# A change to a kernel

A Trainium2 kernel in raw Bass. Each change is traced through the code before it is run; then its result is given, and at the end why.

## The inputs

From the reference program:

~~~python
D_MODEL = 1024
BATCH = 1
SEQ = 1024
DEPTH = 1
SSM_WIDTH = D_MODEL // 2
SSM_GROUP = 16
SSM_GROUPS = SSM_WIDTH // SSM_GROUP
SSM_STATE = 64
N_HEADS = 8
HEAD_DIM = 64
ATTN_WIDTH = N_HEADS * HEAD_DIM
KV_DIM = HEAD_DIM
IDX_HEADS = 4
IDX_DIM = 64
INDEX_TOPK = 256
Q_BLOCK = 128
N_BRANCH = 2
D_FF = -(-8 * D_MODEL // (3 * 256)) * 256
RMS_EPS = 1e-6
DT_MIN = 1e-3
DT_MAX = 1e-1
IN_SIZES = (SSM_WIDTH, ATTN_WIDTH, KV_DIM, KV_DIM, IDX_HEADS * IDX_DIM, IDX_DIM, IDX_HEADS, N_BRANCH * D_MODEL)
IN_COLS = sum(IN_SIZES)
IN_SPLITS = tuple(int(s) for s in np.cumsum(IN_SIZES)[:-1])
DEPTH_2 = 2
SSD_HEAD_DIM = 64
SSD_WIDTH = D_MODEL
SSD_HEADS = SSD_WIDTH // SSD_HEAD_DIM
SSD_GROUPS = 4
SSD_STATE = 128
SSD_CONV = 4
SSD_CHUNK = 128
SSD_CONV_CH = SSD_WIDTH + 2 * SSD_GROUPS * SSD_STATE
DA_QK_DIM = 64
DA_V_DIM = 128
DA_HEADS = D_MODEL // DA_V_DIM
DA_QK_WIDTH = DA_HEADS * 2 * DA_QK_DIM
DA_WIDTH = DA_HEADS * DA_V_DIM
REL_BUCKETS = 32
REL_MAX_DIST = 128
def setup_inputs(seed=0):
    out = dict(first_inputs(seed))
    for name, value in second_inputs(seed + 1).items():
        if name != "x":
            out[name + "_2"] = value
    return out
def setup_inputs(seed=0):
    import zlib
    import numpy as np
    out = dict(_drawn_inputs(seed))
    spreads = {}
    factors = {'norm1_g': 3.127,
     'A_re': 8.0,
     'B_re': 3.105,
     'B_im': 3.172,
     'C_re': 3.15,
     'C_im': 3.205,
     'b_glu': 8.0,
     'q_norm_g': 8.0,
     'k_norm_g': 8.0,
     'idx_k_norm_g': 6.019}
    for name, (base, spread) in spreads.items():
        noise = np.random.default_rng([zlib.crc32(name.encode()), seed]).standard_normal(out[name].shape)
        drawn = base * np.exp(spread * noise) if base else spread * noise
        out[name] = __import__('jax').numpy.asarray(drawn.astype(out[name].dtype))
    for name, factor in factors.items():
        out[name] = (out[name] * factor).astype(out[name].dtype)
    return out
~~~

## The kernel

This version passes the check below. Parts that the changes do not touch are left out, as marked.

~~~python
from contextlib import ExitStack
import numpy as np
import concourse.bass as bass
from concourse import mybir
from concourse.alu_op_type import AluOpType as ALU
F32 = mybir.dt.float32
F32R = mybir.dt.float32r
U32 = mybir.dt.uint32
ACT = mybir.ActivationFunctionType
AX = mybir.AxisListType
P = 128
L = 1024
D = 1024
TT = L // P
KD = D // P
NC = 512
EPS = 1e-6
DMA = 16
HUGE = 1e30
class Place:
    left = []
    def __init__(self, nc, tag):
        self.nc, self.tag, self.ctx, self.signals, self.numbers = nc, tag, ExitStack(), ExitStack(), []
        self.cleared = []
    def __enter__(self):
        self.ctx.__enter__()
        return self
    def __exit__(self, *a):
        for place in self.cleared:
            place.signals.close()
        if self.numbers and a[0] is None:
            Place.left.append(self)
        return self.ctx.__exit__(*a)
    def close(self):
        self.__exit__(None, None, None)
    def clear_left(self, eng):
        numbers = sorted(n for place in Place.left for n in place.numbers)
        runs = []
        for n in numbers:
            if runs and runs[-1][1] == n:
                runs[-1][1] = n + 1
            else:
                runs.append([n, n + 1])
        for first, end in runs:
            eng.sem_clear(range(first, end))
        self.cleared, Place.left = self.cleared + Place.left, []
    def sb(self, name, shape, dt=F32, side="left"):
        return self.ctx.enter_context(self.nc.sbuf_tensor(f"{self.tag}_{name}", shape, dt, side=side))
    def ps(self, name, shape, dt=F32):
        return self.ctx.enter_context(self.nc.psum_tensor(f"{self.tag}_{name}", shape, dt))
    def sem(self, name):
        sem = self.signals.enter_context(self.nc.semaphore(f"{self.tag}_{name}"))
        self.numbers.append(sem.num)
        return sem
    def store_sem(self, name):
        return self.nc.alloc_semaphore(f"{self.tag}_{name}")
class Link:
    def __init__(self, eng, sem):
        self.eng, self.sem, self.base, self.n = eng, sem, 0, 0
# ... lines 60 to 74 left out
def split_product(pe, out, lhs, rhs, steps, start=True, stop=True, skip=False):
    n = len(steps) * len(PASSES)
    i = 0
    for k in steps:
        for p, q in PASSES:
            mm = pe.matmul(out, lhs(p, k), rhs(q, k), start=start and i == 0, stop=stop and i == n - 1, skip_group_check=skip)
            i += 1
    return mm
# ... lines 83 to 104 left out
class FirstChunk:
# ... lines 106 to 108 left out
        self.loads, self.cols = loads, cols
        assert sum(src.shape[1] for src in loads) == cols
    def load(self, eng, sem):
        at = 0
        for src in self.loads:
            n = src.shape[1]
            eng.dma_start(self.raw[:, :, at:at + n], src.rearrange("(k p) n -> p k n", p=P)).then_inc(sem, DMA)
            at += n
class FirstItems:
    def __init__(self, nc, tag, AT, W, n=2, room=None, shared=None):
        self.n, self.AT, self.W = n, AT, W
        self.spare_sa, self.spare_sw = [], []
        self.place = pl = Place(nc, tag).__enter__()
# ... lines 122 to 133 left out
        self.split = pl.sem("item_split")
    def load(self, eng):
        for i in range(self.n):
            eng.dma_start(self.a[:, i, :], self.AT[i * P:(i + 1) * P, 0:NC]).then_inc(self.loaded[i], DMA)
            eng.dma_start(self.w[:, i, :], self.W[i * P:(i + 1) * P, :]).then_inc(self.loaded[i], DMA)
    def round(self, act):
        for i in range(self.n):
            act.wait_ge(self.loaded[i], 2 * DMA)
            act.activation(self.sa[i][:, 0, :], self.a[:, i, :], ACT.Copy)
            act.activation(self.sw[i][:, 0, :], self.w[:, i, :], ACT.Copy).then_inc(self.rounded, 1)
    def subtract(self, dve):
        for i in range(self.n):
            dve.wait_ge(self.rounded, i + 1)
            dve.tensor_tensor(self.sa[i][:, 1, :], self.a[:, i, :], self.sa[i][:, 0, :].bitcast(F32), ALU.subtract)
            dve.tensor_tensor(self.sw[i][:, 1, :], self.w[:, i, :], self.sw[i][:, 0, :].bitcast(F32),
                              ALU.subtract).then_inc(self.split, 1)
    def close(self):
        self.place.close()
# ... lines 152 to 157 stand in the diff
        self.sa = [flat[:, i * D:(i + 1) * D].rearrange("p (a n) -> p a n", a=2) for i in range(n)]
        self.sw = [flat[:, (n + i) * D:(n + i + 1) * D].rearrange("p (a n) -> p a n", a=2) for i in range(n)]
        self.loaded = [place.sem(f"item_loaded{i}") for i in range(n)]
        self.rounded = place.sem("item_rounded")
        self.split = place.sem("item_split")
    def load(self, eng):
# ... lines 164 to 176 stand in the diff
                              ALU.subtract).then_inc(self.split, 1)
    def close(self):
        self.place.close()
def tiles_of(flat, n=None):
    n = flat.shape[1] // NC if n is None else n
    return [flat[:, i * NC:(i + 1) * NC] for i in range(n)]
PARTS = 4
KQ = KD // PARTS
HT = TT // 2
# ... lines 186 to 195 left out
class SevenProducts:
# ... lines 197 to 204 left out
        self.sa, self.sw = begun.sa + self.more_sa, begun.sw + self.more_sw
# ... lines 206 to 213 left out
        self.loads, self.order = loads, product_order(chunks)
    def feature(self, p, k):
        return self.y[:, p * HT:(p + 1) * HT, k * P:(k + 1) * P]
    def weights(self, c):
        return self.raw if c % 2 == 0 else self.second if c == 1 else self.third
# ... lines 219 to 229 left out
    def load(self, eng, sem):
        for u, src in enumerate(self.loads):
            eng.dma_start(self.raw[:, :, u * P:(u + 1) * P], src.rearrange("(k p) n -> p k n", p=P)).then_inc(sem, DMA)
# ... lines 233 to 342 left out
S_GROUPS, S_CH, S_N = 32, 16, 64
S_J = S_GROUPS // 2
# ... lines 345 to 366 left out
        self.loads = 2
    def load(self, eng):
        n = 3 * S_J
        eng.dma_start(self.small[:, 0:3, :], self.src[:, 0:n].rearrange("p (a j) -> p a j", a=3)).then_inc(self.loaded, DMA)
        eng.dma_start(self.BC[:, :, :, :], self.src[:, n:].rearrange("p (a j c) -> p a j c", a=4, c=S_CH)).then_inc(self.loaded, DMA)
    def cmul(self, eng, ln, o, a, b, shape, neg=False, at0=0):
# ... lines 373 to 387 left out
def first_projection(nc, tag, XT, segments, pre, ss, kept):
    G, B = 8, 4
# ... lines 390 to 394 left out
    N = len(chunks) * G
# ... lines 396 to 403 left out
        acc = pl.ps("acc", [P, B, NC])
        w_ld = pl.sem("w_loaded")
        rounded = pl.sem("w_rounded")
        split = pl.sem("w_split")
        out_st = [pl.sem(f"out_stored{b}") for b in range(B)]
        summed = pl.sem("group_summed")
# ... lines 410 to 422 left out
                def load(c):
                    seg, col, width = chunks[c]
                    if c >= 2:
                        sp.wait_ge(split, c - 1)
                    sp.dma_start(raw[:, :, :width], seg[0].rearrange("(k p) n -> p k n", p=P)[:, :, col:col + width]).then_inc(w_ld, DMA)
# ... lines 428 to 588 left out
                    ss.cmul(pool, link, (Wn[:, 0, :, s, :], Wn[:, 1, :, s, :]), (cB[:, 0, :, :], cB[:, 1, :, :]),
                            [wide_of(q) for q in pw(S_T - 1 - s)], shape, at0=ss.half)
# ... lines 591 to 597 stand in the diff
    N = NP * KP
    NS, R = 4, 8
    final = XT is None
    F0 = begun.n
    items = [(name, k) for name in REDUCED for k in range(KP)]
    place = {item: i for i, item in enumerate(items)}
    early_at, sums_at, late_at, last_at = {}, {}, {}, {}
    for k in range(KP):
        early_at.setdefault(F0 + 4 + (3 * k) // 2, []).append(k)
        sums_at.setdefault(F0 + 6 + (3 * k) // 2, []).append(k)
        late_at[place["P5", k] + R] = k
        last_at[place["P3", k] - 3] = k
    part_at = {place["P2", 0]: (0, 0), place["P6", 0]: (0, 1), place["P5", 0]: (1, 1), place["P7", 0]: (1, 0)}
# ... lines 611 to 619 stand in the diff
        st = pl.sb("st", [P, 6, TT])
# ... lines 621 to 625 left out
        if spare is None:
# ... lines 627 to 640 stand in the diff
        g_ld = pl.sem("gain_loaded")
# ... lines 642 to 645 left out
        split = pl.sem("item_split")
        used = pl.sem("item_used")
        summed = pl.sem("product_tile_summed")
# ... lines 649 to 665 left out
        def rows(k, second):
# ... lines 667 to 669 left out
        def weights(name, k):
            if name in ("P1", "P2"):
                return W[rows(k, name == "P2"), 0:NC]
            if name == "P3":
                return W[rows(k, 1), NC:D]
            q = MADE.index(name)
            return TW[k * P:(k + 1) * P, q * NC:(q + 1) * NC]
# ... lines 677 to 681 left out
        def wait_loaded(eng, j):
            eng.wait_ge(item_ld[(j - F0) % R], sum(loads[j % R if j % R >= F0 else j % R + R:j + 1:R]) * DMA)
# ... lines 684 to 695 left out
        with nc.Block(no_gpsimd_drain=True) as block:
            @block.sync
            def _(sp):
                sp.wait_ge(begun.split, F0)
                def load(j, dst, src):
                    sp.dma_start(dst, src).then_inc(item_ld[(j - F0) % R], DMA)
                waits = list(after)
                def load_tokens(j, dst, k, second, late):
                    while waits and waits[0][0] <= second * KP + k:
                        sp.wait_ge(*waits.pop(0)[1:])
                    load(j, dst, tokens(k, second, late))
                whole = res.rearrange("(t p) n -> p t n", p=P)
                for j in range(F0, N):
                    name, k = items[j]
                    if j >= F0 + R:
                        wait_split(sp, *items[j - R])
                    if j == place["P6", 0]:
# ... lines 713 to 721 stand in the diff
                        load_tokens(j, ring_a[(j - F0) % R], k, 1, 1)
                    for q in early_at.get(j, []):
                        load_tokens(j, RA3[q], q, 0, 1)
                        load_tokens(j, RA2[q], q, 1, 1)
                    if j in late_at:
                        load_tokens(j, RA2[late_at[j]], late_at[j], 1, 0)
                    if j in part_at:
                        t, n = part_at[j]
                        for _, stored, value in waits:
                            sp.wait_ge(stored, value)
# ... lines 732 to 739 left out
                    if not final and j == place["P4", 6]:
                        sp.wait_ge(s4, KP)
# ... lines 742 to 748 stand in the diff
                    else:
# ... lines 750 to 758 left out
                    if k < KP - 1:
                        mm.then_inc(used, 1)
# ... lines 761 to 773 left out
            def _(act):
# ... lines 775 to 783 left out
                def upper(p, k):
                    act.wait_ge(turned, p * KD + k + 1)
                    act.activation(XT[:, 0, k, p * NC:(p + 1) * NC], bank(k), ACT.Copy,
                                   scale=gc[:, k:k + 1]).then_inc(hi, 1)
# ... lines 788 to 794 stand in the diff
                            act.wait_ge(s4, k + 1)
                        if i >= NS:
                            wait_used(act, i - NS)
                        act.activation(sa[i % NS][:, 0, :], a, ACT.Copy)
                        act.activation(sw[i % NS][:, 0, :], w, ACT.Copy).then_inc(rounded, 1)
                    if not final and name == "P4" and k >= KP - PARTS:
                        q = k - (KP - PARTS)
                        if q == 0:
                            act.wait_ge(pre_ld, len(pre.loads) * DMA)
                        at = slice(q * KQ, (q + 1) * KQ)
                        act.activation(pre.ws[:, 0, at, :], pre.raw[:, at, :], ACT.Copy).then_inc(pre_hi, 1)
# ... lines 806 to 823 left out
            def _(dve):
# ... lines 825 to 865 left out
                def lower(p, k):
# ... lines 867 to 927 left out
def reduce_tokens_seven(nc, tag, AT, W, res, out, g, begun, turns, X7, W_next):
    K = W.shape[0]
    KT = K // P
    N = 2 * KT
    NS = 3
    F0 = begun.n
    with Place(nc, tag) as pl:
        a, w = begun.a, begun.w
        sa, sw = X7.sa, X7.sw
# ... lines 937 to 939 left out
        acc = pl.ps("acc", [P, HT, 2, NC])
# ... lines 941 to 947 left out
        used = pl.sem("item_used")
        summed = pl.sem("tile_summed")
# ... lines 950 to 959 left out
        early = pl.sem("first_half_moved")
# ... lines 961 to 1171 left out
    R = X7.RING
# ... lines 1173 to 1181 left out
        room = [X7.y[:, 3 + 2 * s:5 + 2 * s, :].rearrange("p a n -> p (a n)").rearrange("p (a n) -> p a n", a=4) for s in range(2)]
# ... lines 1183 to 1185 left out
        acc = pl.ps("acc", [P, 2, 3, NC])
# ... lines 1187 to 1194 left out
        split = pl.sem("operand_split")
        summed = pl.sem("product_summed")
# ... lines 1197 to 1443 left out
def merge_branches(nc, tag, ysT, yaT, Ws, Wa, gT, mT, begun, first_raw, ahead):
    KS = 4
    G = 2 * KD
# ... lines 1447 to 1453 left out
        acc = pl.ps("acc", [P, 4, 2, NC])
        raw_ld = ahead + [pl.sem(f"raw_loaded{i}") for i in range(2 * KS - 1, 4 * KS)]
        rounded = pl.sem("operand_rounded")
        split = pl.sem("operand_split")
        g_ld = [pl.sem(f"gates_loaded{s}") for s in range(2)]
        first = pl.sem("first_branch_summed")
        summed = pl.sem("group_summed")
# ... lines 1461 to 1539 left out
A_H, A_D = 8, 64
I_H = 4
# ... lines 1542 to 1548 left out
    R = WI0 + I_H - Q0
# ... lines 1550 to 1559 left out
        acc = pl.ps("acc", [P, B, NC])
# ... lines 1561 to 1570 left out
        stored = pl.sem("features_stored")
# ... lines 1572 to 1710 left out
def masks_and_gates(nc, tag, F, wi, M, XT, Wg, gT, constants):
    FIRST = TOPK // P
    CW, G, B = 2 * P, 4, 4
    chunks = Wg.shape[1] // CW
    blocks = list(range(FIRST, TT))
    NB = len(blocks)
    ON_ACT = (NB - 2, NB - 1)
# ... lines 1718 to 1734 left out
        acc = pl.ps("acc", [P, 2, 2, NC])
# ... lines 1736 to 1743 left out
        used = pl.sem("relu_used")
# ... lines 1745 to 1748 left out
        masked = pl.sem("blocks_masked")
# ... lines 1750 to 1756 left out
        split = pl.sem("w_split")
        summed = pl.sem("group_summed")
# ... lines 1759 to 1771 left out
                def load(c):
                    sp.dma_start(w[:, c % 2, :, :], Wv[:, :, c * CW:(c + 1) * CW]).then_inc(w_ld[c % 2], DMA)
# ... lines 1774 to 1946 left out
def attend_and_scan(nc, tag, F, V, M, ident, yT, p1, prm, kept, ysT, W_ssm, ahead):
    PAIRS = A_H // 2
    N = 2 * TT
# ... lines 1950 to 1952 left out
    place = {}
# ... lines 1954 to 1960 left out
    with Place(nc, tag) as pl:
        X = pl.sb("X", [P, 2, 2, L], F32R)
        K = pl.sb("K", [P, 2, L], F32R)
# ... lines 1964 to 1970 left out
        pS = pl.ps("pS", [P, 2, 2, NC])
        pE = pl.ps("pE", [P, TT, P])
        pO = pl.ps("pO", [P, 2, P])
        acc = pl.ps("acc", [P, 4, P])
# ... lines 1975 to 1996 left out
        masked = pl.sem("logits_masked")
# ... lines 1998 to 2000 left out
        summed = pl.sem("values_summed")
# ... lines 2002 to 2414 left out
H2, P2, G2, N2 = 16, 64, 4, 128
X2 = H2 * P2
# ... lines 2417 to 2419 left out
D_H, D_QK, D_V = 8, 64, 128
# ... lines 2421 to 2429 left out
def even_inputs(nc, tag, XT, pre, rest, Wx, Wqk, qkT, Wdt, cw, cb, ident, bcT, xbt, rel_bias, one_hot, skew, far, lam, lam_src, mixer):
    G, B = 8, 4
    chunks = [(W, dst, func, i * NC) for W, dst, func in rest for i in range(W.shape[1] // NC)]
    NA = len(chunks) * G
# ... lines 2434 to 2436 left out
    NP = len(pairs_of)
# ... lines 2438 to 2442 left out
    R = 5
# ... lines 2444 to 2466 left out
        lower = x[:, :, :].rearrange("p a n -> p (a n)")[:, 0:B * NC].bitcast(F32R).rearrange("p (b n) -> p b n", b=B)
# ... lines 2468 to 2481 left out
        rows = bank[:, 6:8, :]
# ... lines 2483 to 2485 left out
        split = pl.sem("w_split")
        summed = pl.sem("group_summed")
# ... lines 2488 to 2987 left out
        self.early, self.xbt, self.bcT = early, xbt, bcT
        self.first_b_c = early[:, 0:2 * G2 * P].rearrange("p (g l) -> p g l", g=2 * G2)
        self.first_inputs = early[:, 2 * G2 * P:2 * G2 * P + XB2]
        self.place = pl = Place(nc, tag).__enter__()
# ... lines 2992 to 2999 left out
        self.masks = pl.sem("masks_made")
# ... lines 3001 to 3007 left out
    def load(self, sp):
        for k, src in self.parameters:
            sp.dma_start(self.hd[:, k, :], src.partition_broadcast(P)).then_inc(self.loaded, DMA)
# ... lines 3011 to 3067 left out
        self.place = pl = Place(nc, tag).__enter__()
# ... lines 3069 to 3077 left out
        ahead = self.skew[P - 1:P - 1 + P * n].rearrange("(p n) -> p n", n=n)
# ... lines 3079 to 3098 left out
def ssd_mixer(nc, tag, mixer, attention, xbt, bcT, z, norm_w, ident, yT):
    NCH = TT
    DT, EA, DS, EL, NA, A0 = range(6)
    pr, hd, tri, neg = mixer.pr, mixer.hd, mixer.tri, mixer.neg
    with Place(nc, tag) as pl:
        NS = 3
        X = [mixer.first_inputs] + [pl.sb(f"X{s}", [P, XB2]) for s in range(1, NS)]
# ... lines 3106 to 3149 left out
        tr = pl.sem("transposed")
# ... lines 3151 to 3401 left out
def bucket_one_hot():
# ... lines 3403 to 3408 left out
    bucket = np.where(rel < 0, BUCKETS, bucket)
# ... lines 3410 to 3419 stand in the diff
        S = pl.sb("S", [P, 2, 2, L])
        E = pl.sb("E", [P, 2, 2, L])
        W = pl.sb("W", [P, 2, L])
# ... lines 3423 to 3425 left out
        junk = pl.sb("junk", [P, HT, D_V])
# ... lines 3427 to 3435 stand in the diff
        sw_in = pl.sem("weight_scaled")
        b_in = pl.sem("bias_ready")
        logits_done = pl.sem("head_logits_ready")
# ... lines 3439 to 3441 left out
        masked = pl.sem("logits_biased")
# ... lines 3443 to 3447 left out
        summed = pl.sem("values_summed")
# ... lines 3449 to 3464 left out
        with nc.Block(no_gpsimd_drain=True) as block:
            @block.sync
            def _(sp):
                sp.dma_start(sw[:, :], subln.rearrange("(p o) -> p o", o=1), allow_slow_non_contiguous=True).then_inc(w_ld, DMA)
                start.load_values(sp, 1)
                start.load_gates(sp, 1)
                for h in range(2, D_H):
                    sp.wait_ge(summed, (h - 1) * TT + 2)
                    start.load_values(sp, h)
# ... lines 3474 to 3479 stand in the diff
                pool.sem_inc(yt_free, 1)
                def store(h):
                    pool.wait_ge(h_mv, (h + 1) * PIECES + 1)
                    pool.dma_start(yT[bass.ds(h * P, P), :], YT[:, :, :].rearrange("p a b -> p (a b)")).then_inc(out_st, DMA)
                    if h + 1 < D_H:
                        pool.wait_ge(out_st, (h + 1) * DMA)
                        pool.sem_inc(yt_free, 1)
                pool.memset(flip[:, :], 0.0).then_inc(zeroed, 1)
# ... lines 3488 to 3497 left out
            def _(pe):
# ... lines 3499 to 3543 left out
                def body(h, s, r, first, last):
# ... lines 3545 to 3547 left out
                    for k in range(TT):
# ... lines 3549 to 3556 left out
                            values(h, s, r, k - 1, first)
# ... lines 3558 to 3565 stand in the diff
            @block.vector
            def _(dve):
                dve.sem_inc(masked, 2)
                dve.sem_inc(comb, 2)
                dve.sem_inc(gat, 2)
                dve.wait_ge(w_ld, DMA)
                dve.tensor_scalar(sw[:, :], sw[:, :], 1.0 - LAM_INIT, None, ALU.mult).then_inc(sw_in, 1)
# ... lines 3573 to 3709 left out
R_H, R_D = 16, 128
R_W = R_H * R_D
# ... lines 3712 to 3715 left out
def level_masks():
    s = np.arange(P)[:, None]
    parts = []
    for h in HALVES:
        b, t = np.divmod(np.arange(HP), h)
        for later in (1, 0):
            q = b * 2 * h + later * h + t
# ... lines 3723 to 3729 stand in the diff
    MW = 2 * LEVELS * HP + P
    Wv = W.rearrange("(k p) n -> p k n", p=P)
# ... lines 3732 to 3747 left out
    turns = {}
# ... lines 3749 to 3756 left out
    with Place(nc, tag) as pl:
# ... lines 3758 to 3764 left out
        F = pl.sb("F", [P, 3, L])
        V = pl.sb("V", [P, 2, C, R_D])
        G = pl.sb("G", [P, 2, C, R_D])
# ... lines 3768 to 3770 left out
        KT = pl.sb("KT", [P, 2, C, R_D])
        AT = pl.sb("AT", [P, 2, C, P])
        EL = pl.sb("EL", [P, 2, C])
        ST = pl.sb("ST", [P, R_D])
        O = pl.sb("O", [P, 2, C, R_D])
# ... lines 3776 to 3785 stand in the diff
        zeroed = pl.sem("zeroed")
# ... lines 3787 to 3790 left out
        split = pl.sem("w_split")
        summed = pl.sem("group_summed")
# ... lines 3793 to 3806 left out
        tr = pl.sem("transposed")
# ... lines 3808 to 3829 left out
        def items(step, begin=None):
# ... lines 3831 to 3835 left out
        with nc.Block(no_gpsimd_drain=True) as block:
            @block.sync
            def _(sp):
                def load(o):
                    what, h = head_of(o)
                    if o >= 2:
                        sp.wait_ge(split, o - 1)
                    for i in range(2):
                        col = (2 * what + i) * R_W + h * R_D
                        sp.dma_start(raw[:, :, i * P:(i + 1) * P], Wv[:, :, col:col + P]).then_inc(w_ld, DMA)
# ... lines 3846 to 3848 left out
                sp.dma_start(mk[:, :], masks).then_inc(loaded, DMA)
# ... lines 3850 to 3852 left out
                def step(n, j):
# ... lines 3854 to 3857 left out
                    if Cs and j == 6:
                        sp.wait_ge(tm, turns["O", n - 2, 1] + 1)
                        sp.dma_start(yT[(n - 2) * P:(n - 1) * P, :], YT[:, :, :].rearrange("p c t -> p (c t)")
                                     ).then_inc(out_st, DMA)
# ... lines 3862 to 3871 stand in the diff
                def group(g):
# ... lines 3873 to 3895 left out
                def step(n, j):
# ... lines 3897 to 3921 left out
                    if B:
                        i = m * C + j
                        if j == 0:
                            pe.wait_ge(moved, 4 * ig_chunk(m) + 4)
                            pe.wait_ge(at, m * SUBS + SUBS)
                            pe.wait_ge(tm, turns["K", m, 1] + 1)
# ... lines 3928 to 3930 left out
                        if j < C - 1:
                            pe.matmul(pS[:, j % 2, 0:R_D], KT[:, sb, j, :], V[:, sb, j, :], start=True, stop=True,
                                      skip_group_check=True)
                        mm = pe.matmul(pO[:, j % 2, 0:R_D], AT[:, sb, j, :], V[:, sb, j, :], start=True, stop=j == 0)
                        if j:
# ... lines 3936 to 3941 stand in the diff
                    if A and j in (5, 6):
                        pe.wait_ge(ke, n + 1)
                        turn(("K", n, j - 5), lambda c: KE[:, c * P:(c + 1) * P])
                items(step)
            @block.vector
            def _(dve):
# ... lines 3948 to 3978 left out
                def step(n, j):
                    A, B, Cs, Pn = kind(n)
                    m, s, sb = n - 1, n % 2, 1 - n % 2
                    if Cs and j == 0:
                        dve.wait_ge(sqd, (n - 1) * C)
# ... lines 3984 to 3986 left out
                        dve.wait_ge(hi, n - 1)
# ... lines 3988 to 3994 stand in the diff
                        dve.tensor_scalar(f, f, lw[:, 3, n + 1:n + 2], lw[:, 2, n + 1:n + 2],
# ... lines 3996 to 4006 left out
                    if A and j < LEVELS:
                        h = HALVES[j]
                        dve.wait_ge(es, n * LEVELS + j + 1)
                        for e in range(2):
                            for w, x, u in ((1, Q, 1 - e), (0, KK, e)):
                                d = factors(n, j, w)[:, :, :, u, :]
                                last = dve.tensor_tensor(d, sides(x[:, s, :], h)[:, :, e, :, u, :], d, ALU.mult)
                        last.then_inc(qk, 1)
                    if A and j == 2:
                        dve.wait_ge(ex, n + 1)
                        dve.tensor_tensor(F[:, n % 3, :], Q[:, s, :], F[:, n % 3, :], ALU.mult)
                        dve.tensor_tensor(KE[:, :], KK[:, s, :], KE[:, :], ALU.mult).then_inc(ke, 1)
                    if B:
                        i = m * C + j
                        dve.wait_ge(ch, i + 1)
                        if j == 0:
                            dve.tensor_copy(ST[:, :], pS[:, 0, 0:R_D]).then_inc(su, 1)
                        elif j < C - 1:
                            dve.wait_ge(su, m * (C - 1) + j)
                            dve.scalar_tensor_tensor(ST[:, :], ST[:, :], EL[:, sb, j:j + 1], pS[:, j % 2, 0:R_D],
                                                     ALU.mult, ALU.add).then_inc(su, 1)
# ... lines 4028 to 4033 stand in the diff
                        take(n, n * SUBS + j + 1, j + 1)
                items(step, begin)
            @block.scalar
            def _(act):
# ... lines 4038 to 4060 left out
                def move(key, dst):
                    k = turns[key]
                    act.wait_ge(tr, k + 1)
                    if key[0] == "O":
                        act.activation(dst[:, 0::2, :], pK[:, 0::2, :], ACT.Copy, scale=nw[:, :])
                        act.activation(dst[:, 1::2, ::-1], pK[:, 1::2, :], ACT.Copy, scale=nw[:, :]).then_inc(tm, 1)
                    else:
                        act.activation(dst, pK[:, :, :], ACT.Copy).then_inc(tm, 1)
                def step(n, j):
                    A, B, Cs, Pn = kind(n)
                    m, s, sb = n - 1, n % 2, 1 - n % 2
                    if Cs and j == 0:
# ... lines 4073 to 4079 stand in the diff
                        act.activation(d, d, ACT.Exp).then_inc(es, 1)
                    if A and j == 0:
# ... lines 4082 to 4088 left out
                        act.activation(KE[:, :], KE[:, :], ACT.Exp).then_inc(ex, 1)
# ... lines 4090 to 4116 left out
                    if B:
                        i = m * C + j
                        act.wait_ge(om, i + 1)
                        if i >= 2:
# ... lines 4121 to 4126 stand in the diff
                pl.clear_left(pool)
                def rounded_part(o):
# ... lines 4129 to 4136 left out
                def begin():
                    pool.memset(AT[:], 0.0).then_inc(zeroed, 1)
                    pool.memset(ones[:, :], 1.0).then_inc(zeroed, 1)
                def exponents(n, j):
# ... lines 4141 to 4144 left out
                    for e in range(2):
# ... lines 4146 to 4148 left out
                        last = pool.tensor_tensor(factors(n, j, 0)[:, :, :, e, :], mid, b[:, :, :, e, :], ALU.subtract)
                    last.then_inc(ds, 1)
                def step(n, j):
# ... lines 4152 to 4155 left out
                    if A and j == 0:
                        if n:
                            pool.wait_ge(tr, turns["K", n - 1, 1] + 1)
                        for e in range(2):
                            b, edge = parity(BB[:, s, :], e), (P - 1) * (1 - e)
                            last = pool.tensor_tensor(parity(KE[:, :], e), b[:, :, edge:edge + 1].to_broadcast([P, C // 2, P]), b,
# ... lines 4162 to 4178 left out
Z_AT, XBC_AT, DT_AT = 0, X2, X2 + XB2 + G2 * N2
# ... lines 4180 to 4182 left out
def build_program(nc, a, out):
# ... lines 4184 to 4195 left out
    yT, x3 = scratch("y_even", 2 * D, L), scratch("x3", L, D)
    yhT = scratch("y_odd", R_W, L)
    TW = [scratch(f"weight_sums_{n}", a[n].shape[1] // 2, 4 * NC) for n in ("w_ffn_down", "even_w_out_2", "odd_w_out_2")]
    Place.left = []
    with ExitStack() as ctx:
        ident = ctx.enter_context(nc.sbuf_tensor("ident", [P, P], F32))
# ... lines 4202 to 4204 left out
        with ExitStack() as first:
            XT = first.enter_context(nc.sbuf_tensor("l0_XT", [P, 2, KD, L], F32R, side="right"))
            late = Place(nc, "l0s").__enter__()
            with Place(nc, "l0w") as pw:
                pre = FirstChunk(pw, NC, [w[:, 0:NC]])
# ... lines 4210 to 4215 left out
            F = merge_place.sb("F", [P, 8, L])
            with Place(nc, "att") as pa:
# ... lines 4218 to 4225 left out
                ahead = [merge_place.sem(f"raw_loaded{i}") for i in range(7)]
                attend_and_scan(nc, "aa", F, V, M, ident, yaT, p1, s5, kept, ysT, a["w_proj_ssm"][0], ahead)
        begun = FirstItems(nc, "out1_first", mT, a["w_out"][0], 1)
# ... lines 4229 to 4233 left out
                               raw_w[:3], down_place.sb("split", [P, 6 * D], F32R, side="right"))
        with Place(nc, "ffn") as pl:
# ... lines 4236 to 4240 left out
            stored, sums_stored = swiglu_up(nc, "up", X7, a["w_ffn_gate"][0], a["w_ffn_up"][0], hT, begun,
# ... lines 4242 to 4244 left out
        far = dif.sb("far", [P, D_H])
        lam = dif.sb("lam", [P, 1])
        flip = dif.sb("flip", [P, P])
        early = Place(nc, "ssd_early").__enter__()
        first_loads = early.sb("first", [P, 2 * G2 * P + XB2])
        with Place(nc, "l1_room") as pl:
            room = tiles_of(pl.sb("tiles", [P, 56 * NC]))
        with Place(nc, "l1") as pl:
            XT = pl.sb("XT", [P, 2, KD, L], F32R)
            pre = FirstChunk(pl, NC, [e[:, Z_AT:Z_AT + NC]])
            spare = out1_first.sw[0][:, :, :].rearrange("p a n -> p (a n)")[:, 0:D].rearrange("p (a n) -> p a n", a=2)
# ... lines 4256 to 4261 left out
            even_inputs(nc, "even", XT, pre, (
# ... lines 4263 to 4267 left out
                far, lam, [a[n][0] for n in ("lambda_q1_2", "lambda_k1_2", "lambda_q2_2", "lambda_k2_2")], mixer)
        out2_place = Place(nc, "out2_first").__enter__()
        raw = tiles_of(out2_place.sb("raw", [P, 6 * NC], side="right"))
        begun = FirstTiles(yT, a["even_w_out_2"][0], out2_place, raw[:3], raw[3:], out2_place.sb("split", [P, 6 * D], F32R, side="right"))
# ... lines 4272 to 4298 stand in the diff
                @block.gpsimd
                def _(pool):
                    pl.clear_left(pool)
def kernel(**inputs):
# ... lines 4303 to 4305 left out
    rows = [arrays.pop(n).reshape(S_J, P).T for n in ("A_re", "A_im")]
# ... lines 4307 to 4321 left out
~~~

## The check

Each version is built for the chip and then run in the instruction-level simulator with its race detector on. The run must end, and the outputs must be finite and agree with the reference within bounds. A version can fail by a data race, a semaphore race, a deadlock, NaN or inf, wrong values, a read of memory that it has not written, or a refusal by the build. The simulator fills memory that was never written with NaN and refuses most reads of bytes that still belong to an earlier tile.

## Change 1, to the kernel above

~~~diff
--- before.py
+++ after.py
@@ -152,6 +152,7 @@
 class FirstTiles:
     def __init__(self, AT, W, place, raw_a, raw_w, flat):
         self.n, self.AT, self.W = len(raw_a), AT, W
+        self.ahead, self.early = [], 0
         self.place, self.flat = place, flat
         self.a, self.w = raw_a, raw_w
         n = self.n
@@ -164,13 +165,27 @@
         for i in range(self.n):
             eng.dma_start(self.a[i], self.AT[i * P:(i + 1) * P, 0:NC]).then_inc(self.loaded[i], DMA)
             eng.dma_start(self.w[i], self.W[i * P:(i + 1) * P, 0:NC]).then_inc(self.loaded[i], DMA)
-    def round(self, act):
-        for i in range(self.n):
+    def look_ahead(self, place, tiles):
+        self.ahead = list(tiles)
+        self.ahead_ld = [place.sem(f"ahead_loaded{i}") for i in range(len(self.ahead))]
+    def load_ahead(self, eng):
+        for i, (a, w) in enumerate(self.ahead):
+            rows = slice((self.n + i) * P, (self.n + i + 1) * P)
+            eng.dma_start(a, self.AT[rows, 0:NC]).then_inc(self.ahead_ld[i], DMA)
+            eng.dma_start(w, self.W[rows, 0:NC]).then_inc(self.ahead_ld[i], DMA)
+    def multiply(self, pe, banks, i, tiles):
+        self.early = i + 1
+        pe.wait_ge(self.split, i + 1)
+        for t in tiles:
+            split_product(pe, banks[:, t, :], lambda q, _: self.sa[i][:, q, t * P:(t + 1) * P],
+                          lambda q, _: self.sw[i][:, q, :], range(1), start=i == 0, stop=False, skip=True)
+    def round(self, act, some=None):
+        for i in some or range(self.n):
             act.wait_ge(self.loaded[i], 2 * DMA)
             act.activation(self.sa[i][:, 0, :], self.a[i], ACT.Copy)
             act.activation(self.sw[i][:, 0, :], self.w[i], ACT.Copy).then_inc(self.rounded, 1)
-    def subtract(self, dve):
-        for i in range(self.n):
+    def subtract(self, dve, some=None):
+        for i in some or range(self.n):
             dve.wait_ge(self.rounded, i + 1)
             dve.tensor_tensor(self.sa[i][:, 1, :], self.a[i], self.sa[i][:, 0, :].bitcast(F32), ALU.subtract)
             dve.tensor_tensor(self.sw[i][:, 1, :], self.w[i], self.sw[i][:, 0, :].bitcast(F32),
@@ -591,7 +606,7 @@
 MADE = ("P5", "P7", "P4", "P6")
 REDUCED = ("P1", "P2", "P6", "P5", "P7", "P3", "P4")
 INTO = {"P1": (0, 0, 0), "P2": (1, 0, 0), "P6": (0, 0, 1), "P5": (1, 1, 1), "P7": (0, 1, 1), "P3": (1, 0, 1), "P4": (0, 1, 0)}
-def reduce_blocks(nc, tag, AT, W, TW, res, out, g, begun, spare, long, short, turns=None, XT=None, pre=None, after=(), sums_stored=(), room=None):
+def reduce_blocks(nc, tag, AT, W, TW, res, out, g, begun, spare, long, short, turns=None, XT=None, pre=None, after=(), sums_stored=(), room=None, banks=None):
     K = W.shape[0]
     KP = K // P // 2
     NP = len(REDUCED)
@@ -611,9 +626,10 @@
     early_of = {k: j for j, some in early_at.items() for k in some}
     late_of = {k: j for j, k in late_at.items()}
     part_of = {part: j for j, part in part_at.items()}
+    A0 = F0 + len(begun.ahead)
     loads = [0] * N
     for j in range(F0, N):
-        loads[j] = 1 + (items[j][0] in ("P1", "P2", "P4")) + 2 * len(early_at.get(j, [])) + (j in late_at) + (j in part_at)
+        loads[j] = (j >= A0) * (1 + (items[j][0] in ("P1", "P2", "P4"))) + 2 * len(early_at.get(j, [])) + (j in late_at) + (j in part_at)
     with Place(nc, tag) as pl:
         y = pl.sb("y", [P, TT, D])
         sq = pl.sb("sq", [P, D]) if room is None else room
@@ -627,14 +643,14 @@
             spare = pl.sb("sa3", [P, 2, NC], F32R), pl.sb("sw3", [P, 2, NC], F32R)
         sa, sw = begun.sa + [spare[0]], begun.sw + [spare[1]]
         long, short = list(long), list(short)
-        extra = 3 * KP - 2 * F0 + 2 * R - len(long) - len(short)
+        extra = 3 * KP - 2 * A0 + 2 * R - len(long) - len(short)
         if extra > 0:
             long += tiles_of(pl.sb("tiles", [P, extra * NC]))
         RA2, RA3 = ([(short or long).pop(0) for _ in range(KP)] for _ in range(2))
-        RA = list(begun.a) + [long.pop(0) for _ in range(F0, KP)]
-        ring_w = list(begun.w) + [long.pop(0) for _ in range(F0, R)]
+        RA = list(begun.a) + [a for a, _ in begun.ahead] + [long.pop(0) for _ in range(A0, KP)]
+        ring_w = [w for _, w in begun.ahead] + list(begun.w) + [long.pop(0) for _ in range(A0, R)]
         ring_a = [long.pop(0) for _ in range(R)]
-        acc = pl.ps("acc", [P, 2, HT, NC])
+        acc = pl.ps("acc", [P, 2, HT, NC]) if banks is None else banks[:, :, :].rearrange("p (b t) n -> p b t n", b=2)
         def bank(k):
             return acc[:, 1 - k // HT, k % HT, :]
         item_ld = [pl.sem(f"item_loaded{s}") for s in range(R)]
@@ -713,9 +729,10 @@
                         assert not waits
                         for stored, value in sums_stored:
                             sp.wait_ge(stored, value)
-                    if name == "P1":
-                        load_tokens(j, RA[k], k, 0, 0)
-                    load(j, ring_w[(j - F0) % R], weights(name, k))
+                    if j >= A0:
+                        if name == "P1":
+                            load_tokens(j, RA[k], k, 0, 0)
+                        load(j, ring_w[(j - F0) % R], weights(name, k))
                     if name == "P2":
                         load_tokens(j, ring_a[(j - F0) % R], k, 1, 0)
                     if name == "P4":
@@ -742,7 +759,11 @@
                         pre.load(sp, pre_ld)
             @block.tensor
             def _(pe):
+                if begun.early:
+                    pe.sem_inc(used, begun.early)
                 for i, (name, k) in enumerate(items):
+                    if i < begun.early:
+                        continue
                     s, (b, _, _) = i % NS, INTO[name]
                     if i < F0:
                         pe.wait_ge(begun.split, i + 1)
@@ -788,7 +809,10 @@
                 for i, (name, k) in enumerate(items):
                     if i >= F0:
                         a, w = operands(i)
-                        wait_loaded(act, i)
+                        if i < A0:
+                            act.wait_ge(begun.ahead_ld[i - F0], 2 * DMA)
+                        else:
+                            wait_loaded(act, i)
                         if name in ("P6", "P5", "P7"):
                             act.wait_ge(s2, k + 1)
                         if name == "P3":
@@ -3410,10 +3434,11 @@
     return (bucket[None, :] == np.arange(BUCKETS + 1)[:, None]).astype(np.float32)
 BIAS_STEP, SQUARE_STEPS, GATE_STEP, NORM_STEP, TURN_STEPS = 0, (6, 1), 2, 3, (4, 5, 6)
 TURN_TILES = ((0, 3), (3, 6), (6, 8))
-def diff_attend(nc, tag, start, far, lam, subln, ident, flip, yT, begun):
+def diff_attend(nc, tag, start, far, lam, subln, ident, flip, yT, begun, banks):
     N = 2 * TT
     with Place(nc, tag) as pl:
         near, X, VG = start.near, start.X, start.VG
+        pl.sb("ahead", [P, 2 * len(begun.ahead) * NC])
         VG.append(pl.sb("VG1", [P, 2, TT, D_V]))
         near_ld, x_ld, v_ld, g_ld = start.near_ld, start.x_ld, start.v_ld, start.g_ld
         B = pl.sb("B", [P, 2, L])
@@ -3427,9 +3452,9 @@
         hs = pl.sb("hs", [P, 2, 4, TT])
         YT = pl.sb("YT", [P, TT, P])
         sw = pl.sb("sw", [P, 1])
-        pS = pl.ps("pS", [P, 2, 2, NC])
-        pE = pl.ps("pE", [P, TT, P])
-        pO = pl.ps("pO", [P, 2, NC])
+        pS = banks[:, 0:4, :].rearrange("p (a b) n -> p a b n", a=2)
+        pE = banks[:, 4:6, :].rearrange("p b (c n) -> p (b c) n", n=P)
+        pO = banks[:, 6:8, :]
         pH = pO[:, :, D_V:NC].rearrange("p b (k n) -> p b k n", n=P)
         PIECES = len(TURN_TILES)
         w_ld = pl.sem("weight_loaded")
@@ -3474,6 +3499,8 @@
                     sp.wait_ge(gat, h + 1)
                     start.load_gates(sp, h)
                 begun.load(sp)
+                sp.wait_ge(logits_done, D_H)
+                begun.load_ahead(sp)
             @block.gpsimd
             def _(pool):
                 pl.clear_left(pool)
@@ -3558,8 +3585,14 @@
                         elif not first:
                             values(h - 1, 1 - s, r if s else r - 1, TT - 1, h == 1)
                         turn(h, k)
+                        if last and k == TT - 2:
+                            pe.wait_ge(masked, 2 + D_H * N)
+                            begun.multiply(pe, banks, 0, range(0, 2))
+                        if last and k == TT - 1:
+                            begun.multiply(pe, banks, 0, range(2, HT))
                 heads(pe, body)
                 values(D_H - 1, 1, (D_H - 1) // 2, TT - 1)
+                begun.multiply(pe, banks, 1, range(HT))
                 pe.wait_ge(kept, D_H * TT + 2)
                 for i in range(PIECES):
                     turn_head(D_H - 1, 1, i, i % 2)
@@ -3723,7 +3756,7 @@
             parts.append((s // (2 * h) == q[None, :] // (2 * h)) & (s % (2 * h) // h == 1 - later))
     parts.append(s == np.arange(P)[None, :])
     return np.concatenate(parts, axis=1).astype(np.uint16)
-def odd_recurrence(nc, tag, XT, W, lower, masks, norm_w, ident, yT, pre, begun, KE):
+def odd_recurrence(nc, tag, XT, W, lower, masks, norm_w, ident, yT, pre, begun, KE, banks):
     C = TT
     CW = 2 * P
     CHUNKS = 2 * R_H
@@ -3776,10 +3809,8 @@
         junk = pl.sb("junk", [P, 2, R_D])
         hs = pl.sb("hs", [P, 2, 4, C])
         YT = pl.sb("YT", [P, C, P])
-        acc = pl.ps("acc", [P, 2, NC])
-        pA = pl.ps("pA", [P, 2, NC])
-        pK = pl.ps("pK", [P, 4, P])
-        pO = pl.ps("pO", [P, 2, NC])
+        acc, pA, pO = banks[:, 0:2, :], banks[:, 2:4, :], banks[:, 5:7, :]
+        pK = banks[:, 4, :].rearrange("p (c n) -> p c n", n=P)
         pS = pO[:, :, 2 * R_D:3 * R_D]
         loaded = pl.sem("loaded")
         chain = pl.sem("dve")
@@ -3862,10 +3893,11 @@
                         if n < R_H + 1:
                             sp.wait_ge(out_st, (n - 1) * DMA)
                             sp.sem_inc(yt_free, 1)
-                        if n == R_H:
-                            sp.wait_ge(summed, 4 * CHUNKS)
-                            sp.wait_ge(tr, turns["K", R_H - 1, 1] + 1)
-                            begun.load(sp)
+                    if n == R_H and j == 0:
+                        sp.wait_ge(summed, 4 * CHUNKS)
+                        sp.wait_ge(tr, turns["K", R_H - 1, 1] + 1)
+                        begun.load(sp)
+                        begun.load_ahead(sp)
                 items(step)
             @block.tensor
             def _(pe):
@@ -3936,6 +3968,8 @@
                             pe.wait_ge(su, m * (C - 1) + j)
                             mm = pe.matmul(pO[:, j % 2, 0:R_D], F[:, m % 3, j * P:(j + 1) * P], ST[:, :], start=False, stop=True)
                         mm.then_inc(ch, 1)
+                    if n == R_H + 1 and j < 2:
+                        begun.multiply(pe, banks, j, range(HT))
                     if Cs and j in (3, 4):
                         pe.wait_ge(hg, n - 1)
                         turn(("O", n - 2, j - 3), lambda c: O[:, s, c, :])
@@ -3988,7 +4022,7 @@
                         dve.tensor_tensor(O[:, s, :, :], O[:, s, :, :], hs[:, s, 3, :].unsqueeze(2).to_broadcast([P, C, R_D]),
                                           ALU.mult).then_inc(hn, 1)
                     if n == R_H + 1 and j == 1:
-                        begun.subtract(dve)
+                        begun.subtract(dve, (2,))
                     if Pn and j == 5:
                         f = F[:, (n + 1) % 3, :]
                         dve.wait_ge(sg, n + 2)
@@ -4028,6 +4062,8 @@
                         if j == 0 and m >= 2:
                             dve.wait_ge(tr, turns["O", m - 2, 1] + 1)
                         dve.tensor_copy(O[:, sb, j, :], pO[:, j % 2, 0:R_D]).then_inc(om, 1)
+                        if m == R_H - 1 and j >= C - 2:
+                            begun.subtract(dve, (j - C + 2,))
                     if A:
                         if j == 0:
                             take(n, n * SUBS, 0)
@@ -4073,7 +4109,7 @@
                         act.wait_ge(hm, n - 1)
                         act.activation(hs[:, s, 2, :], hs[:, s, 1, :], ACT.Sqrt).then_inc(hr, 1)
                     if n == R_H + 1 and j == 1:
-                        begun.round(act)
+                        begun.round(act, (2,))
                     if A and j < LEVELS:
                         act.wait_ge(ds, n * LEVELS + j + 1)
                         d = DD[:, buf(n, j)].rearrange("p w q t -> p (w q t)")
@@ -4121,6 +4157,8 @@
                             act.wait_ge(sqd, i - 1)
                         act.activation(junk[:, j % 2, :], pO[:, j % 2, 0:R_D], ACT.Square,
                                        accum_out=hs[:, sb, 0, j:j + 1]).then_inc(sqd, 1)
+                        if m == R_H - 1 and j in (C - 3, C - 2):
+                            begun.round(act, (j - C + 3,))
                 items(step, begin)
             @block.gpsimd
             def _(pool):
@@ -4272,27 +4310,32 @@
         attention = AttentionStart(nc, "da_first", qkT, vg, skew)
         ssd_mixer(nc, "ssd", mixer, attention, xbt, bcT, z, a["ssd_norm_w_2"][0], ident, yT[0:X2, :])
         early.close()
-        stored = diff_attend(nc, "da", attention, far, lam, a["subln_w_2"][0], ident, flip, yT[X2:X2 + D, :], begun)
+        with Place(nc, "l2_room") as pl:
+            room = tiles_of(pl.sb("tiles", [P, 44 * NC]))
+        begun.look_ahead(out2_place, zip(room[0:5], room[5:10]))
+        with ExitStack() as shared:
+            banks = shared.enter_context(nc.psum_tensor("attention_banks", [P, 8, NC], F32))
+            stored = diff_attend(nc, "da", attention, far, lam, a["subln_w_2"][0], ident, flip, yT[X2:X2 + D, :], begun, banks)
         attention.close()
         o = a["odd_w_in_2"][0]
-        with Place(nc, "l2_room") as pl:
-            room = tiles_of(pl.sb("tiles", [P, 44 * NC]))
         with Place(nc, "l2") as pl:
             XT = pl.sb("XT", [P, 2, KD, L], F32R)
             pre = FirstChunk(pl, 2 * P, [o[:, 0:P], o[:, R_W:R_W + P]])
             reduce_blocks(nc, "out2", yT, a["even_w_out_2"][0], TW[1], x2, x3, a["norm_w_2"][1], begun, None,
-                          room[:32], room[32:], (ident, flip), XT, pre, stored)
+                          room[10:32], room[32:], (ident, flip), XT, pre, stored)
             begun.close()
             mixer.close()
+            banks = ctx.enter_context(nc.psum_tensor("odd_banks", [P, 8, NC], F32))
             KE = pl.sb("KE", [P, L])
             raw_w = tiles_of(pre.raw[:, :, :].rearrange("p k n -> p (k n)"))
             flat = XT[:, :, :, :].rearrange("p a k l -> p (a k l)")
             begun = FirstTiles(yhT, a["odd_w_out_2"][0], Place(nc, "out3_first").__enter__(), tiles_of(KE) + raw_w[3:], raw_w[:3],
                                flat[:, 0:6 * D])
+            begun.look_ahead(begun.place, zip(room[12:17], room[17:22]))
             stored = odd_recurrence(nc, "hg", XT, o, a["hgrn_lower_bounds_2"], a["level_masks"], a["hgrn_norm_w_2"][0], ident,
-                                    yhT, pre, begun, KE)
+                                    yhT, pre, begun, KE, banks)
             reduce_blocks(nc, "out3", yhT, a["odd_w_out_2"][0], TW[2], x3, out[0], a["final_norm_w_2"], begun, None,
-                          room[12:32], room[36:], after=stored)
+                          room[22:32], room[36:], after=stored, banks=banks)
             begun.close()
         with Place(nc, "end") as pl:
             with nc.Block(no_gpsimd_drain=True) as block:
~~~

### Trace

1. The hunks, in order.
 - `FirstTiles`: gains `ahead`, `early`, `look_ahead` (one semaphore `ahead_loaded{i}` per pair), `load_ahead`, `multiply`, and `some` on `round`/`subtract`.
 - `reduce_blocks`: gains `banks`, `A0 = F0 + len(begun.ahead)`, new `loads`, `extra`, `RA`, `ring_w` and `acc`; it skips loads below `A0`, skips early items on PE, and waits on `ahead_ld` on Act.
 - `diff_attend`: takes `banks` (pS 0-3, pE 4-5, pO 6-7), reserves "ahead", loads ahead, and multiplies items 0 and 1 early.
 - `odd_recurrence`: takes `banks` (acc 0-1, pA 2-3, pK 4, pO 5-6); loading moves to `n == R_H`, j 0; round and subtract are spread out; `multiply` runs at `n == R_H + 1`.
 - `build_program`: `l2_room` moves before `diff_attend`; `shared` holds the PSUM of `diff_attend`; `odd_banks` is held to the end; room slices change.

2. Counts in `reduce_blocks` for out2. K = 2048 gives KP = 8; F0 = 3, A0 = 8, R = 8. Long is `room[10:32]`, 22 tiles, and short has 12. `extra` = 24 - 16 + 16 - 34 = -10, so nothing is added. RA has 3 + 5 + 0 = 8 tiles, which is KP. `ring_w` has 5 + 3 + 0 = 8, which is R. For out3, long is 10 and short 8, so `extra` = 6, as before (24 - 6 + 16 - 28 = 6). The counts agree.

3. Does `ring_w` place item 3's weights correctly? Slot (3-3)%8 = 0 is the first ahead w; item 7 gives slot 4, the fifth. Item 8 gives slot 5, `begun.w[0]`; that raw tile is free after `sp.wait_ge(begun.split, F0)`. Item 11 reuses slot 0 after `wait_split(sp, *items[j - R])` for item 3. Closed.

4. Are the ahead rows right and already written? Rows are (3+i)*128, i = 0..4, so 384 to 1023. In out2 these lie in `yT[0:X2]`, X2 = 1024, written by `ssd_mixer` before `diff_attend`. In out3 they are heads 3 to 7; by n = 15, j = 6, sync has waited `out_st` for 14 heads. Closed.

5. SBUF of the ahead tiles. In out2, `room[0:10]` is 20 KiB, and `pl.sb("ahead", [P, 2 * 5 * NC])` is the first allocation of `da`. `l2_room` closes just before, so both start at the same left position. In out3, `flat[:, 0:6*D]` covers 12 tiles of XT and `room[12:22]` follows it inside XT. The wait `summed >= 4 * CHUNKS` comes before the loads, so PE has finished with XT. Closed. The room base matches XT if `attention` is on the right; closing `early`, a left place, while it is open suggests so, but its allocation is left out.

6. PSUM in `diff_attend`. `multiply(0, 0..1)` writes banks 0-1 and the second call banks 2-3, both within pS. `pe.wait_ge(masked, 2 + D_H * N)` asks for 2 + 8*16 = 130, all logits read, counting the initial two. Is the last logits product issued by k = TT-2? The lines between 3549 and 3556 that issue logits are left out. The position of `begun.round` and `begun.subtract` in `diff_attend` is also left out; `multiply` waits on `split`, so a late position would be a deadlock. Neither can be decided here.

7. The partial sums in out2. They lie in `attention_banks`, and the stack closes before `acc = pl.ps("acc", [P, 2, HT, NC])` is allocated. Do the bytes match? Eight banks are taken and eight given back, so `acc[:, 0, t]` is bank t, and P1 has `INTO` (0, 0, 0). The Trainium skill's PSUM page says data and written-bits persist in physical PSUM. The name differs, though, and a check by tensor name could object. The kernel already passes tiles across closed allocations in `l1_room` and `l2_room`, so access by address is in use; this remains a minor risk.

8. `odd_recurrence` order. At n = 16, sync loads at j = 0 after `tr` of K(15,1), which PE issues at n = 15, j = 6. Act rounds item 0 at j = 5 and item 1 at j = 6; DVE subtracts them at j = 6 and 7, after `om`. PE multiplies at n = 17, j = 0 and 1, with `split` 1 and 2. Item 2 follows at n = 17, j = 1. Neither Act nor DVE needs PE's n = 17 work before items 0 and 1 are split. No cycle is visible. Banks 0-3 are free: PE has passed `moved` and `at` for head 15.

9. `used`. PE adds 2 for items 0 and 1, which are skipped. Both have k < KP - 1 and would have added one each. The matmuls were issued in an earlier kernel phase. The counts agree.

10. `item_ld` counts. Slot s is (j-3)%8, and `loads[j]` drops the main loads for j < 8. `early_at` begins at F0 + 4 = 7: item 7 carries `load_tokens(j, RA3[q], q, 0, 1)` and `load_tokens(j, RA2[q], q, 1, 1)` for q = 0, so `loads[7]` = 2 on `item_ld[4]`, value 32. Items 3 to 6 have none. Item 8 has 1 + 1 + 2 = 4, and its own wait covers all four.

11. Is each slot's earlier group still complete before the next group adds to it? Before the change, `loads[7]` was 1 + 1 + 2 = 4 and Act's `wait_loaded(act, 7)` required 64 before item 7 was rounded. Splitting item 7 therefore proved all four loads complete, and `wait_split(sp, *items[7])` at j = 15 made the next use of `item_ld[4]` safe.

12. Now item 7 takes `if i < A0: act.wait_ge(begun.ahead_ld[i - F0], 2 * DMA)`, on semaphore `ahead_loaded4`. The two early loads are not waited for there. Their user comes at `sums_at` = F0 + 6 = 9 and needs `item_ld[4]` at 32 (`wait_loaded` of 7). Sync at j = 15 needs only item 7's split, then issues two loads, a P2 weight and a token tile, on `item_ld[4]`.

13. Does anything else order those? At j = 11 to 14 sync waits for splits of items 3 to 6, none of which depends on the early loads. Split of 7 comes before index 9. So by count alone 16 from item 15 plus 16 from item 7 make the 32 of the wait; whether one early tile can still be landing then rests on the summing engine's left-out lines. The Trainium skill's DMA page states that two DMAs in flight on one semaphore can fill each other's count, and that DMA completion is not FIFO per issuing engine. The same counts hold in out3, where F0 and A0 are as in out2. The summing engine's own lines are left out, but `early_of` and `sums_at` fix the index of the wait.

14. Forecast. The printed lines show one lost ordering: `item_ld[4]` takes item 15's increments without proof that item 7's two early loads were observed. Timing would usually hide it; a detector of semaphore ordering should not. The undecided placement of round and subtract in `diff_attend`, which could be a deadlock, and the renamed PSUM tensor rank below it. A semaphore race is the likeliest failure, with a real chance that the left-out lines restore the order.

Verdict before the run: it fails with a semaphore race (chance of passing: 36 in 100).

### Result

The version read memory that it had not written, or went out of bounds.

~~~text
RuntimeError: Attempt to read data for psum tensor out2_acc (id: 22) accessed memory that's potentially conflicting with
  - attention_banks (line 4317, 
~~~

## Trying a fix

Step 7: `out2_acc` (id 22) finds its partial sums still recorded as `attention_banks` bytes; the message is cut after line 4317. Out2 needs that live tensor passed through `banks`, as out3 does. For steps 11 to 13's suspected separate race, the guess is that it needs Act's item 7 wait on `item_ld[4]` back.

~~~diff
--- before.py
+++ after.py
@@ -812,5 +812,5 @@
                         if i < A0:
                             act.wait_ge(begun.ahead_ld[i - F0], 2 * DMA)
-                        else:
+                        if loads[i]:
                             wait_loaded(act, i)
                         if name in ("P6", "P5", "P7"):
@@ -4314,7 +4314,7 @@
             room = tiles_of(pl.sb("tiles", [P, 44 * NC]))
         begun.look_ahead(out2_place, zip(room[0:5], room[5:10]))
-        with ExitStack() as shared:
-            banks = shared.enter_context(nc.psum_tensor("attention_banks", [P, 8, NC], F32))
-            stored = diff_attend(nc, "da", attention, far, lam, a["subln_w_2"][0], ident, flip, yT[X2:X2 + D, :], begun, banks)
+        shared = ExitStack()
+        banks = shared.enter_context(nc.psum_tensor("attention_banks", [P, 8, NC], F32))
+        stored = diff_attend(nc, "da", attention, far, lam, a["subln_w_2"][0], ident, flip, yT[X2:X2 + D, :], begun, banks)
         attention.close()
         o = a["odd_w_in_2"][0]
@@ -4323,7 +4323,8 @@
             pre = FirstChunk(pl, 2 * P, [o[:, 0:P], o[:, R_W:R_W + P]])
             reduce_blocks(nc, "out2", yT, a["even_w_out_2"][0], TW[1], x2, x3, a["norm_w_2"][1], begun, None,
-                          room[10:32], room[32:], (ident, flip), XT, pre, stored)
+                          room[10:32], room[32:], (ident, flip), XT, pre, stored, banks=banks)
             begun.close()
             mixer.close()
+            shared.close()
             banks = ctx.enter_context(nc.psum_tensor("odd_banks", [P, 8, NC], F32))
             KE = pl.sb("KE", [P, L])
~~~

Out2 now writes and reads one tensor throughout, and its eight banks are released before `odd_banks` takes eight, so no space is added. The extra wait asks for 32 at item 7, both loads issued earlier by sync, so it adds no cycle; items 3 to 6 skip it. Out3's half of the change has likely not run yet, and the SBUF base of the room tiles still rests on left-out lines, so a hidden second fault remains possible. Chance of passing: 72 in 100.

The patched version passed the check.

The run confirms that out2 may finish the sums through the still allocated tensor; the patched version was not run on a chip. The products and bank addresses are unchanged, so that part mends ownership for the check alone. The `loads[i]` hunk is unproven: "needs" in the try's cause guesses at the summing engine's left-out lines. Act now waits at item 7 for two early loads, as it did before the change.

## Why change 1 failed

The rule comes from the stated check: most reads of bytes that still belong to an earlier tile are refused. Before the change, `diff_attend` and `reduce_blocks` each allocated their own PSUM and no partial sum crossed between them.

Likely only the checker objects: both tensors fill all eight banks, and the Trainium skill's PSUM page says that data and written-bits persist in physical PSUM.

The trace in hindsight. Step 7 found the place and dropped it: "this remains a minor risk". It compared the renamed PSUM with the tiles of `l1_room` and `l2_room`. Those are not alike: the `room` handles carry tile data under the name that wrote it, whereas here one name writes and another reads. The check's own wording, with `shared` closing before `pl.ps("acc", ...)`, would have shown it.

Steps 11 to 14 ranked a semaphore race on `item_ld[4]` first. The arithmetic for that slot is right: `loads[7]` is 2, `loads[15]` is 2, and the wait for 7 is 32. Whether item 15's increments come after the summing engine's wait, or after the increments which that wait counts, rests on left-out lines; either order would make them safe. The failing run reported no such race, and the patched version waits on Act, so neither run settles it.

Step 10's count for item 8 is wrong: `place["P2", 0]` is 8, so `(j in part_at)` adds one and `loads[8]` is 5, not 4; the forecast did not rest on it. Step 6's feared deadlock did not occur: its lines are unchanged in the patched version, which passed.

To carry over. When data, such as the partial sums of an accumulation, is written in one phase and read in another, check that the later phase reads it through the tensor that wrote it and that no other tensor is written over its bytes in between; equal addresses do not satisfy the simulator.
